# A change to a kernel

A Trainium2 kernel in raw Bass. Each change is traced through the code before it is run; then its result is given, and at the end why.

## The inputs

From the reference program:

~~~python
D_MODEL = 1024
BATCH = 1
SEQ = 512
DEPTH = 2
DEC_BATCH = 8
DEC_SEQ = 1
PAST_LEN = 256
PAGE_SIZE = 128
N_A = DEPTH // 2
N_B = DEPTH - N_A
HEAD_DIM = 64
N_HEADS = D_MODEL // (2 * HEAD_DIM)
QK_DIM = N_HEADS * 2 * HEAD_DIM
V_DIM = N_HEADS * 2 * HEAD_DIM
D_FF = ((8 * D_MODEL // 3 + 255) // 256) * 256
CONV_WIDTH = 31
ROPE_THETA = 10000.0
Q_BLOCK = 128
EPS = 1e-6
LAMBDA_STD = 0.1
kernel_name = "yoco_conformer_diffattn_step"
_drawn_inputs = setup_inputs
def setup_inputs(seed: int = 0) -> dict:
    key = jax.random.key(seed)
    ks = jax.random.split(key, 32)
    n_pages = PAST_LEN // PAGE_SIZE
    n_pool = (DEC_BATCH * n_pages * 5) // 4
    f32 = jnp.float32
    nrm = lambda k, shape, s: jax.random.normal(k, shape, f32) * s
    gain = lambda k, shape: 1.0 + 0.02 * jax.random.normal(k, shape, f32)
    page_table = jax.random.permutation(ks[5], n_pool)[:DEC_BATCH * n_pages]
    page_table = page_table.reshape(DEC_BATCH, n_pages).astype(jnp.int32)
    return {
        "x_prompt": nrm(ks[0], (BATCH, SEQ, D_MODEL), 1.0),
        "x_sample": nrm(ks[1], (DEC_BATCH, DEC_SEQ, D_MODEL), 1.0),
        "state_conv": nrm(ks[2], (N_A, DEC_BATCH, CONV_WIDTH - 1, D_MODEL), 0.5),
        "cache_k": nrm(ks[3], (n_pool, PAGE_SIZE, N_HEADS, 2 * HEAD_DIM), 1.0),
        "cache_v": nrm(ks[4], (n_pool, PAGE_SIZE, N_HEADS, 2 * HEAD_DIM), 1.0),
        "page_table": page_table,
        "norm_ffn": gain(ks[6], (DEPTH, 2, D_MODEL)),
        "ffn_w_in": nrm(ks[7], (DEPTH, 2, D_MODEL, 2 * D_FF), D_MODEL ** -0.5),
        "ffn_w_out": nrm(ks[8], (DEPTH, 2, D_FF, D_MODEL), D_FF ** -0.5),
        "norm_mix": gain(ks[9], (DEPTH, D_MODEL)),
        "conv_w_in": nrm(ks[10], (N_A, D_MODEL, 2 * D_MODEL), D_MODEL ** -0.5),
        "conv_b_in": nrm(ks[11], (N_A, 2 * D_MODEL), 0.02),
        "conv_dw": nrm(ks[12], (N_A, CONV_WIDTH, D_MODEL), CONV_WIDTH ** -0.5),
        "conv_dw_b": nrm(ks[13], (N_A, D_MODEL), 0.02),
        "conv_ln_g": gain(ks[14], (N_A, D_MODEL)),
        "conv_ln_b": nrm(ks[15], (N_A, D_MODEL), 0.02),
        "conv_w_out": nrm(ks[16], (N_A, D_MODEL, D_MODEL), D_MODEL ** -0.5),
        "conv_b_out": nrm(ks[17], (N_A, D_MODEL), 0.02),
        "kv_norm": gain(ks[18], (D_MODEL,)),
        "w_kv": nrm(ks[19], (D_MODEL, QK_DIM + V_DIM), D_MODEL ** -0.5),
        "w_q": nrm(ks[20], (N_B, D_MODEL, QK_DIM), D_MODEL ** -0.5),
        "lambda_q1": nrm(ks[21], (N_B, HEAD_DIM), LAMBDA_STD),
        "lambda_k1": nrm(ks[22], (N_B, HEAD_DIM), LAMBDA_STD),
        "lambda_q2": nrm(ks[23], (N_B, HEAD_DIM), LAMBDA_STD),
        "lambda_k2": nrm(ks[24], (N_B, HEAD_DIM), LAMBDA_STD),
        "subln_g": gain(ks[25], (N_B, 2 * HEAD_DIM)),
        "w_o": nrm(ks[26], (N_B, V_DIM, D_MODEL), V_DIM ** -0.5),
        "norm_final": gain(ks[27], (D_MODEL,)),
    }
def setup_inputs(seed=0):
    import zlib
    import numpy as np
    out = dict(_drawn_inputs(seed))
    spreads = {}
    factors = {'norm_ffn': 3.76,
     'norm_mix': 2.667,
     'conv_b_in': 2.754,
     'conv_ln_g': 3.259,
     'conv_ln_b': 2.867,
     'kv_norm': 2.906,
     'lambda_q1': 4.077,
     'lambda_k1': 6.874,
     'subln_g': 41.346,
     'norm_final': 9.702,
     'conv_b_out': 5.392}
    for name, (base, spread) in spreads.items():
        noise = np.random.default_rng([zlib.crc32(name.encode()), seed]).standard_normal(out[name].shape)
        drawn = base * np.exp(spread * noise) if base else spread * noise
        out[name] = __import__('jax').numpy.asarray(drawn.astype(out[name].dtype))
    for name, factor in factors.items():
        out[name] = (out[name] * factor).astype(out[name].dtype)
    return out
~~~

## The kernel

This version passes the check below. Parts that the changes do not touch are left out, as marked.

~~~python
import math
from contextlib import ExitStack
import numpy as np
import concourse.bass as bass
from concourse import mybir
from concourse.alu_op_type import AluOpType as ALU
F32 = mybir.dt.float32
F32R = mybir.dt.float32r
BF16 = mybir.dt.bfloat16
I32 = mybir.dt.int32
ACT = mybir.ActivationFunctionType
AX = mybir.AxisListType
P = 128
D = 1024
KD = D // P
SEQ = 512
NS = 8
T = SEQ + NS
HALF = T // 2
# ... lines 20 to 23 left out
CW = 31
# ... lines 25 to 30 left out
LAM_INIT = 0.8 - 0.6 * math.exp(-0.3 * 1)
# ... lines 32 to 35 left out
PAIRS = KD // 2
ITEMS = 7
GW = 2 * P
NEG = -1.0e30
# ... lines 40 to 47 left out
C_ID, C_ROT, C_MASK, C_PAIR, C_EVEN, C_ODD = 0, P, 2 * P, 3 * P, 3 * P + HD, 3 * P + HD + 1
NCST = C_ODD + 1
# ... lines 50 to 52 left out
STEPS_OF = (B11, B21, T3, N2, N1, T4, B22)
# ... lines 54 to 58 left out
    def __init__(self, kind, tiles, chunks, weights, f=0, part=0):
        self.kind, self.tiles, self.chunks, self.weights, self.f, self.part = kind, tiles, chunks, weights, f, part
        self.groups = PARTS[part] // 2 if kind == "up" else chunks // 4
        self.items = ITEMS * self.groups if kind == "up" else chunks
        self.final = kind in ("conv_out", "o") or kind == "down" and part == len(PARTS) - 1
        self.chunk0 = self.unit0 = self.pair0 = self.h0 = self.group0 = self.set = self.next = self.prev = None
# ... lines 65 to 80 left out
        made = []
        for part, n in enumerate(PARTS):
# ... lines 83 to 85 left out
    phases = (ffn(0) + [Phase("conv_in", KD, 2 * KD, pair(c_in[0])), Phase("conv_out", KD, KD, square(c_out[0]))]
              + ffn(1) + [Phase("k", KD, KD, square(w_kv[:, 0:D])), Phase("v", KD, KD, square(w_kv[:, D:2 * D]))]
              + ffn(2) + [Phase("q", KD, KD, square(w_q[0])), Phase("o", KD, KD, square(w_o[0]))] + ffn(3))
    item = unit = pairs = h = sets = group = 0
    for ph in phases:
        ph.chunk0, ph.unit0, ph.pair0, ph.h0, ph.group0 = item, unit, pairs, h, group
# ... lines 92 to 101 left out
        if ph.kind in ("conv_in", "k", "q") or ph.kind == "up" and ph.part == 0:
            ph.set = sets
            sets += 1
        elif ph.kind in ("v", "up"):
# ... lines 106 to 109 left out
def trunk(nc, xT, vec_d, cst_d, rope_d, lam_d, stateT, state, cache_k, cache_v, pages, w_in, w_out, c_in, c_out,
          w_kv, w_q, w_o, y_d, conv_d, new_state_d, k_d, v_d, vs_d):
    q_dram = nc.dram_tensor("q_dram", (NS, D), F32, kind="Internal").ap()
    phases = plan(w_in, w_out, c_in, c_out, w_kv, w_q, w_o)
    KIND = {}
    for ph in phases:
        KIND.setdefault(ph.kind, []).append(ph)
    last_phase = phases[-1]
    with ExitStack() as ctx:
        def sb(name, shape, dt=F32):
            return ctx.enter_context(nc.sbuf_tensor(name, shape, dt))
        def sem(name):
            return ctx.enter_context(nc.semaphore(name))
# ... lines 123 to 134 left out
        h_hi = place("h_hi", [P, KF, T], F32R)
        h_lo = place("h_lo", [P, KF, T], F32R)
# ... lines 137 to 140 left out
        rstd = place("rstd", [P, T])
        acc = place("acc", [P, T])
        sq = place("sq", [P, 2, T])
        t_gate = place("t_gate", [P, 2, T])
        t_act = place("t_act", [P, 2, T])
        t_out = place("t_out", [P, 2, T])
        vec = place("vec", [P, NVEC])
        cst = place("cst", [P, NCST])
        ones_d = place("ones_d", [P, P])
        ident_b = place("ident_b", [P, P], BF16)
        mask_b = place("mask_b", [P, P], BF16)
# ... lines 152 to 154 left out
        sub_g = place("sub_g", [P, 1])
        lam_s = place("lam_s", [1, 8])
# ... lines 157 to 172 left out
        XG, HH, HL = where["xg_hi"][0], where["h_hi"][0], where["h_lo"][0]
        room = MIX * T * 4
        def over(base, size, items):
            made, at = [], base
            for name, shape in items:
                made.append(place(name, shape, at=at))
                at = where[name][1]
            assert at <= base + size, (items, at - base - size)
            return made
        lam_row, lam_prod = over(XG + 60320, 2080, [("lam_row", [1, 4, HD]), ("lam_prod", [1, 2, HD])])
# ... lines 183 to 201 left out
        class Room:
            def __init__(self, name, combos_at, raw_at, up_at, hi_at, lo_at):
# ... lines 204 to 210 left out
                self.h_lo = put("hs_lo", [P, KD, T], lo_at, F32R)
        low = Room("low", 0, 79040, 103616, 62400, 108160)
# ... lines 213 to 218 stand in the diff
        K_SLOTS = [page[:, i, :] for i in range(4)]
        V_FIRST = [page[:, 4, :], page[:, 5, :], spare[:, 0, :], spare[:, 1, :], page_4[:, :]]
        V_ALL = K_SLOTS + V_FIRST
        BATCH = NS // 2
        ps_all = ctx.enter_context(nc.psum_tensor("ps_all", [P, 8, 512], F32))
# ... lines 224 to 230 stand in the diff
        s1_added, s2_added, s3_added, s4_added = ([sem(f"s{k}_added{i}") for i in range(2)] for k in range(1, 5))
        p1_copied, taken, gate_made, h_made = sem("p1_copied"), sem("taken"), sem("gate_made"), sem("h_made")
# ... lines 233 to 235 left out
        weights_ready = sem("weights_ready")
        chunk_used = sem("chunk_used")
        drained = sem("drained")
        act_done = sem("act_done")
        h_hi_made = sem("h_hi_made")
        h_ready = sem("h_ready")
        xg_hi_made = sem("xg_hi_made")
        xg_ready = sem("xg_ready")
# ... lines 244 to 249 left out
        rstd_made = sem("rstd_made")
        inputs = sem("inputs")
        in_rope = [sem("in_rope_k"), sem("in_rope_q")]
        const_done = sem("const_done")
        mask_made = sem("mask_made")
        lam_step = sem("lam_step")
# ... lines 256 to 260 left out
        v_copied = sem("v_copied")
        vs_copied = sem("vs_copied")
        k_out, kv_out = sem("k_out"), sem("kv_out")
        out_done = sem("out_done")
# ... lines 265 to 275 left out
        x_in = [sem(f"x_in{i}") for i in range(4)]
# ... lines 277 to 312 left out
        N_IN = 16 * 3
        N_K_OUT, N_KV_OUT = 16 * KD, 16 * (KD + 1)
        N_OUT = 16 * (KD + 2)
        block = ctx.enter_context(nc.Block())
# ... lines 317 to 323 left out
        W11, S1, W22, S3, W12 = range(5)
        BLOCK_OF = (W11, W12, S3, W11, S1, W22, W12)
        FREED_BY = {S3: 2, S1: 4, W22: 5, W11: 6, W12: 6}
        raw_loads = []
        filled = [0] * 10
        need = [0] * 10
        landed = {}
        for ph in phases:
# ... lines 332 to 349 stand in the diff
            return raw[:, s, 0:width] if s < 4 else rooms[ph.f].raw[:, s - 4, 0:width]
        def adds_of(ph, g):
            second = in_second(ph, g)
# ... lines 353 to 356 left out
        def sums_of(ph, g, i):
            return ITEMS * (ph.group0 + g) + TAKEN_BY[i]
# ... lines 359 to 364 stand in the diff
            return vec[:, at:at + 1]
# ... lines 366 to 370 left out
        SET_AFTER = {("down", 0): 1, ("conv_out", 0): 2, ("down", 1): 3, ("down", 2): 5, ("o", 0): 6, ("down", 3): None}
        READY_BEFORE = {}
        COPIED_BEFORE = {}
        ready = copied = 0
# ... lines 375 to 378 left out
        SUMS_BEFORE = {("down", 0): KD, ("conv_out", 0): 2 * KD, ("down", 1): 3 * KD, ("down", 2): 4 * KD,
# ... lines 380 to 386 stand in the diff
        Q0 = KIND["q"][0].unit0
# ... lines 388 to 415 left out
        def fresh(ph):
            return ph.kind in ("conv_in", "k", "q") or ph.kind == "up" and ph.part == 0 and ph.f != 2
        def store_pairs(engine, half, pairs):
            cols = slice(half * HALF, (half + 1) * HALF)
            for i in pairs:
                engine.wait_ge(final_done[half], 2 * i + 2)
                engine.dma_start(y_d[:, 2 * i:2 * i + 2, cols], x[:, 2 * i:2 * i + 2, cols]).then_inc(out_done, 16)
# ... lines 423 to 434 stand in the diff
                sp.dma_start(past[m % 4], stateT[:, m]).then_inc(in_past, 16)
# ... lines 436 to 447 left out
            def load_v_page(i):
# ... lines 449 to 451 left out
                if before is not None:
                    sp.wait_ge(v_page_used, before + 1)
                sp.dma_start(V_ALL[slot], page_of(i, cache_v)).then_inc(v_page_full[slot], 16)
            first = phases[0]
# ... lines 456 to 464 stand in the diff
            load(first, 3)
            load(first, 4)
            for m in range(4):
                load_past(m)
            for ph in phases:
# ... lines 470 to 488 left out
                else:
                    if ph.kind == "up" and ph.part == 0 and ph.f == 1:
                        sp.wait_ge(h_ready, ph.h0)
# ... lines 492 to 498 stand in the diff
                        for m in range(4, KD):
                            load_past(m)
            store_pairs(sp, 0, range(KD // 2))
            store_pairs(sp, 1, (1, 3))
            sp.wait_ge(k_out, N_K_OUT)
            sp.wait_ge(kv_out, N_KV_OUT)
# ... lines 505 to 510 stand in the diff
                tiles = tiles or range(ph.tiles)
                pe.wait_ge(weights_ready, n + 1)
                if c < 2 and ph.prev.kind == "up":
                    last = ph.prev.groups - 1
                    pe.wait_ge(taken, sums_of(ph.prev, last, 4 if c else 5 if last % 2 == 0 else 3))
                elif u >= 2:
                    pe.wait_ge(drained, u - 1)
                opening = (c == 0 or c == 1 and ph.kind == "conv_out") and ph.kind != "v"
                for k in tiles:
                    if k in between:
# ... lines 521 to 527 stand in the diff
                        hi, lo, ready = h_hi[:, MIX + k], h_lo[:, MIX + k], (o_lo_made, HEADS + 1 if 1 in halves else k + 1)
                    else:
                        hi, lo, ready = xg_hi[:, k], xg_lo[:, k], (xg_ready, READY_BEFORE[ph.set] + k + 1)
                    if opening or ph.kind == "o" and c < 2:
                        pe.wait_ge(*ready)
                    for i, (w, m) in enumerate(((w_hi, hi), (w_hi, lo), (w_lo, hi))):
                        for s in halves:
                            mm = nc.tensor.matmul(unit[slot][:, s, :], w[:, ring, k * P:(k + 1) * P],
                                                  m[:, s * HALF:(s + 1) * HALF], start=k == 0 and i == 0,
                                                  stop=k == ph.tiles - 1 and i == 2)
                if halves[-1] == 1 and tiles[-1] == ph.tiles - 1:
                    mm.then_inc(chunk_used, 1)
                elif ph is last_phase and c == KD - 1:
                    mm.then_inc(half_used, 1)
            def product(ph, g, i, q, pairs=range(PAIRS)):
                n, room = ph.chunk0 + ITEMS * g + i, rooms[ph.f]
                bank, ring = bank_of(g, i) + q, n % RING
                if pairs[0] == 0 and q == 0:
# ... lines 546 to 549 left out
                    elif i < 4 and g:
# ... lines 551 to 556 stand in the diff
                    if g == 0 and ph.part == 0:
                        pe.wait_ge(xg_ready, READY_BEFORE[ph.set] + j + 1 + (SEGMENT_OF[i] if j == PAIRS - 1 else 0))
                    hi, lo = room.x_hi[:, j, STEPS_OF[i], :], room.x_lo[:, j, STEPS_OF[i], :]
# ... lines 560 to 596 left out
            def variance(sums, free, stat):
                if not free:
                    pe.wait_ge(const_done, 3)
                pe.wait_ge(summed, sums)
                if free:
                    pe.wait_ge(*free)
                for s in range(2):
                    mm = nc.tensor.matmul(stat[:, s, :], ones_d[:, :], acc[:, s * HALF:(s + 1) * HALF], start=True, stop=True)
                mm.then_inc(var_done, 1)
# ... lines 606 to 759 left out
            for ph in phases:
# ... lines 761 to 769 left out
                def up():
                    for g in range(ph.groups):
                        if g == 0 and ph.part == 0:
# ... lines 773 to 778 left out
# ... lines 779 to 804 stand in the diff
                        elif ph.kind == "o" and c < 2:
                            chunk(ph, c, halves=(1,))
# ... lines 807 to 832 left out
        def _(act):
            def round_hi(n):
                item = items[n]
                ph, width = item.ph, (item.ph.tiles if item.ph.kind != "up" else KD) * P
                if item.i is None:
                    s, full = landed[n]
                    src = raw_of(ph, s, width)
                    act.wait_ge(raw_full[s], full)
                else:
                    g, second = item.group - ph.group0, in_second(ph, item.group - ph.group0)
                    src = block_of(ph, g, BLOCK_OF[item.i])
                    if item.i in (0, 1, 5):
                        s, full = landed[item.group, BLOCK_OF[item.i]]
                        act.wait_ge(raw_full[s], full)
                    else:
                        act.wait_ge({2: s3_added, 3: s2_added, 4: s1_added, 6: s4_added}[item.i][second], adds_of(ph, g))
                if n >= RING:
                    act.wait_ge(chunk_used, n - RING + 1)
                nc.scalar.activation(w_hi[:, n % RING, 0:width], src, ACT.Copy).then_inc(hi_made, 1)
            def step(n):
                if n + 2 < len(items):
                    round_hi(n + 2)
# ... lines 855 to 869 stand in the diff
                    copy_x(s, m)
                    if m % 2:
                        combos_hi(s, j, 0, 7, 4, 2)
                elif m % 2 == 0:
                    copy_x(s, m)
                    combos_hi(s, j, *SEGMENTS[0], 0, 1)
                else:
                    copy_x(s, m)
                    combos_hi(s, j, *SEGMENTS[1], 0, 2)
                    combos_hi(s, j, *SEGMENTS[2], 2, 2)
                    combos_hi(s, j, *SEGMENTS[3], 3, 2)
                    combos_hi(s, j, *SEGMENTS[4], 4, 2)
# ... lines 882 to 892 left out
            def first_square(m):
                if m >= 3:
                    act.wait_ge(summed, m - 1)
                nc.scalar.activation(sq[:, m % 2, :] if m else acc[:, :], x[:, m, :], ACT.Square).then_inc(squared, 1)
# ... lines 897 to 921 stand in the diff
                        act.wait_ge(v_turned, KD)
# ... lines 923 to 949 stand in the diff
                    act.wait_ge(half_added, half + 1)
                    nc.scalar.activation(sq[:, 1, cols], x[:, KD - 1, cols], ACT.Square).then_inc(half_squared, 1)
# ... lines 952 to 955 left out
            def residual(ph):
# ... lines 957 to 964 left out
                for m in range(KD):
                    final = m == KD - 1
                    if final and ph is last_phase:
# ... lines 968 to 975 stand in the diff
                    else:
                        act.wait_ge(drained, ph.unit0 + m + 1)
                    if s in (2, 6):
                        if m == 0 and s == 2:
                            act.wait_ge(out_done, 16 * 2)
                        pair_hi(s, m)
# ... lines 982 to 989 stand in the diff
                    nc.scalar.activation(t_act[:, q, :], t_gate[:, q, :], ACT.Sigmoid, bias=col("b_in", KD + 2 * g + q)
                                         ).then_inc(act_done, 1)
# ... lines 992 to 1163 left out
        def _(dve):
# ... lines 1165 to 1170 left out
            def split_lo(n):
                item = items[n]
                ph, width = item.ph, (item.ph.tiles if item.ph.kind != "up" else KD) * P
                if item.i is None:
                    src = raw_of(ph, landed[n][0], width)
                else:
                    src = block_of(ph, item.group - ph.group0, BLOCK_OF[item.i])
                dve.wait_ge(hi_made, n + 1)
                nc.vector.tensor_tensor(w_lo[:, n % RING, 0:width], src, w_hi[:, n % RING, 0:width], ALU.subtract
                                        ).then_inc(weights_ready, 1)
            def step(n):
                if n + 2 < len(items):
                    split_lo(n + 2)
            def ahead(ph, g, c):
# ... lines 1185 to 1191 stand in the diff
                    i = nc.vector.tensor_tensor(st[:, T3, :], st[:, B22, :], st[:, B12, :], ALU.subtract)
                elif what == N2:
                    dve.wait_ge(x_summed, done + 1)
                    i = nc.vector.scalar_tensor_tensor(st[:, N2, :], st[:, N1, :], -1.0, st[:, B22, :], ALU.mult, ALU.subtract)
                else:
                    dve.wait_ge(x_summed, done + 3)
                    i = nc.vector.scalar_tensor_tensor(st[:, T4, :], st[:, N2, :], -1.0, st[:, B21, :], ALU.mult, ALU.subtract)
                i.then_inc(x_summed, 1)
# ... lines 1200 to 1206 stand in the diff
                if m % 2 == 0:
                    combine_x(s, j, N1)
# ... lines 1209 to 1220 stand in the diff
                        combos_lo(s, j, *SEGMENTS[i], PAIRS + i)
            def x_lo(s, m):
                dve.wait_ge(xg_hi_made, READY_BEFORE[s] + m + 1)
                nc.vector.scalar_tensor_tensor(at(xg_lo, m), at(x, m), gain(s, m), at(xg_hi, m), ALU.mult, ALU.subtract
                                               ).then_inc(xg_ready, 1)
            def rms(stat):
                made[0] += 1
                dve.wait_ge(rooted, made[0])
                link(nc.vector.scalar_tensor_tensor(halves(acc[:, :]), stat, EPS, halves(rstd[:, :]), ALU.add, ALU.mult))
                link(nc.vector.scalar_tensor_tensor(acc[:, :], acc[:, :], -0.5, rstd[:, :], ALU.mult, ALU.mult))
                nc.vector.scalar_tensor_tensor(rstd[:, :], acc[:, :], 1.5, rstd[:, :], ALU.add, ALU.mult).then_inc(rstd_made, 1)
                dve.wait_ge(rstd_made, made[0])
# ... lines 1233 to 1235 left out
            def first_sum(m):
                dve.wait_ge(squared, m + 1)
# ... lines 1238 to 1261 stand in the diff
                nc.vector.scalar_tensor_tensor(pairco[:, :], cst[:, C_ODD:C_ODD + 1], neglam[:, :], cst[:, C_EVEN:C_EVEN + 1],
# ... lines 1263 to 1271 left out
            def up(ph):
# ... lines 1273 to 1290 left out
                def up_first(g):
                    add(g, 6, room.up[:, :, first], room.up[:, :, first], 5, 5)
# ... lines 1293 to 1343 stand in the diff
                    dve.wait_ge(chunk_used, ph.chunk0 + ph.chunks)
# ... lines 1345 to 1356 left out
                    nc.vector.scalar_tensor_tensor(x[:, m, cols], x[:, m, cols], col("final", m), r, ALU.mult, ALU.mult
                                                   ).then_inc(final_done[half], 1)
            def residual(ph):
                key = (ph.kind, ph.f)
                s = SET_AFTER[key]
                for m in range(KD):
                    n = ph.chunk0 + m
                    if ph is last_phase and m == KD - 1:
# ... lines 1365 to 1372 stand in the diff
                        scaled(tm, m % 2).then_inc(drained, 1)
# ... lines 1374 to 1379 left out
                        nc.vector.tensor_tensor(halves(xm), unit[m % 2], halves(xm), ALU.add).then_inc(drained, 1)
# ... lines 1381 to 1388 stand in the diff
                    if m == KD - 1:
# ... lines 1390 to 1393 left out
                        sums = SUMS_BEFORE[key] + KD
# ... lines 1395 to 1401 stand in the diff
                        x_lo(s, m)
# ... lines 1403 to 1426 left out
                def gate(g, q):
                    dve.wait_ge(chunk_used, ph.chunk0 + 4 * g + 2 * q + 1)
                    scaled(t_gate[:, q, :], 0).then_inc(drained, 1)
                    ahead(ph, g, 2 * q)
# ... lines 1431 to 1512 left out
                    attention(ph, sine)
# ... lines 1514 to 1519 stand in the diff
# ... lines 1520 to 1825 left out
    cst = np.concatenate([np.eye(P, dtype=f32), rot, np.where(i[None, :] > i[:, None], NEG, 0.0).astype(f32),
                          (i[:, None] // 2 == np.arange(HD)[None, :]).astype(f32),
                          (i[:, None] % 2 == 0).astype(f32), (i[:, None] % 2 == 1).astype(f32)], axis=1)
# ... lines 1829 to 1862 left out
~~~

## The check

Each version is built for the chip and then run in the instruction-level simulator with its race detector on. The run must end, and the outputs must be finite and agree with the reference within bounds. A version can fail by a data race, a semaphore race, a deadlock, NaN or inf, wrong values, a read of memory that it has not written, or a refusal by the build. The simulator fills memory that was never written with NaN and refuses most reads of bytes that still belong to an earlier tile. The race detector takes semaphore waits and drains, with what follows from them, as order. Queue order serves between TensorE's matmuls and transposes, except in the row-tile case below; on another engine it does not order a compute instruction's write after an earlier compute instruction's read, whatever the distance. It also counts as data races, when nothing orders them, two engines on one PSUM bank and 32-partition quadrant, reads included; two matmuls from different row tiles of one tiling mode into one bank and quadrant; and two Pool instructions in which different Q7 cores both read or both write the same 16 partitions, the cores being counted from each operand's start partition. A wait on an engine's compute instruction covers its earlier compute instructions. Most reads of SBUF or PSUM bytes last written under another tensor's name are refused, padding included.

## Change 1, to the kernel above

~~~diff
--- before.py
+++ after.py
@@ -213,6 +213,10 @@
         high = Room("high", 66560, 0, 24576, 33280, 49920)
         rooms = (low, low, high, low)
         stage, = over(where["t_act"][0], 4 * T * 4, [("stage", [P, 8, HALF])])
+        stage_2, = over(XG + 108160, KD * T * 4, [("stage_2", [P, 8, HALF])])
+        w12_first, = over(XG + 62464, KD * P * 4, [("w12_first", [P, KD * P])])
+        def stage_of(s, j):
+            return stage_2 if s == 0 and j % 2 else stage
         own, dec_o, dec_sq, dec_n, z_dec = over(where["sq"][0], T * 4, [
             (n, [P, HD]) for n in ("own", "dec_o", "dec_sq", "dec_n")] + [("z_dec", [P, NS, HEADS, 2])])
         at_dec = [place("at_dec0", [P, NS * HD], at=where["acc"][0]), place("at_dec1", [P, NS * HD], at=where["sq"][0] + T * 4)]
@@ -224,7 +228,7 @@
         unit = [ps_all[:, 2 * s:2 * s + 2, 0:HALF] for s in range(2)]
         ps_stat = ps_all[:, 4:6, 0:HALF]
         ps_rot = ps_all[:, 6:8, 0:HALF]
-        ps_stat_up = ps_all[:, 6:8, 0:HALF]
+        ps_stat_up = ps_all[:, 0:2, 0:HALF]
         def halves(ap):
             return ap.rearrange("p (a b) -> p a b", a=2)
         raw_full = [sem(f"raw_full{s}") for s in range(10)]
@@ -332,18 +336,18 @@
             of_phase = []
             for g in range(ph.groups if ph.kind == "up" else 0):
                 first_in = ph.group0 + g == 0 or ph.kind == "up" and ph.f == 2 and ph.part == 0 and g == 0
-                for blk in (W11, S3, S1, W22, W12) if first_in else (S3, S1, W22, W11, W12):
+                for blk in (W11, W12, S3, S1, W22) if first_in else (S3, S1, W22, W11, W12):
                     s = blk + 5 * in_second(ph, g)
                     filled[s] += 16
                     landed[ph.group0 + g, blk] = (s, filled[s])
                     a, b = {W11: (0, 0), W12: (0, 1), W22: (1, 1), S1: (1, 0), S3: (1, 0)}[blk]
-                    of_phase.append((s, need[s], ph.weights(g, a, b)))
+                    of_phase.append((s, need[s], ph.weights(g, a, b), g, blk))
                     need[s] = ph.chunk0 + ITEMS * g + FREED_BY[blk] + 1
             for c in range(ph.chunks):
                 s = c % 4
                 filled[s] += 16
                 landed[ph.chunk0 + c] = (s, filled[s])
-                of_phase.append((s, need[s], ph.weights(c)))
+                of_phase.append((s, need[s], ph.weights(c), None, None))
                 need[s] = ph.chunk0 + c + 1
             raw_loads.append(of_phase)
         def raw_of(ph, s, width=KD * P):
@@ -359,6 +363,8 @@
         def ffn_of(s):
             return {0: 0, 2: 1, 4: 2, 6: 3}[s]
         def block_of(ph, g, block):
+            if ph.f == 2 and ph.part == 0 and g == 0 and block == W12:
+                return w12_first[:, :]
             return raw_of(ph, block + 5 * in_second(ph, g))
         def col(name, i):
             at = VEC[name] + i
@@ -380,7 +386,7 @@
                        ("o", 0): 5 * KD, ("down", 3): 6 * KD}
         SQUARES_BEFORE = {key: n + KD * (key != ("down", 0)) for key, n in SUMS_BEFORE.items()}
         MID_DVE = 10
-        EARLY = 5
+        EARLY = 7
         FFN_GROUPS = sum(PARTS) // 2
         LN_DIRECT = 4
         ln_sq = [tile[:, i, :] for tile in (sq, t_out, t_gate, t_act) for i in range(2)]
@@ -423,12 +429,13 @@
         @block.sync
         def _(sp):
             def load(ph, n):
-                s, after, block = raw_loads[phases.index(ph)][n]
+                s, after, source, g, block = raw_loads[phases.index(ph)][n]
                 if after:
                     sp.wait_ge(weights_ready, after)
-                width = GW if ph.kind == "up" else P
-                sp.dma_start(raw_of(ph, s, ph.tiles * P if ph.kind != "up" else KD * P).rearrange("p (k c) -> p k c", c=width),
-                             block).then_inc(raw_full[s], 16)
+                if ph.kind == "up":
+                    sp.dma_start(block_of(ph, g, block).rearrange("p (k c) -> p k c", c=GW), source).then_inc(raw_full[s], 16)
+                else:
+                    sp.dma_start(raw_of(ph, s, ph.tiles * P).rearrange("p (k c) -> p k c", c=P), source).then_inc(raw_full[s], 16)
             def load_past(m):
                 if m >= 4:
                     sp.wait_ge(state_added, m - 3)
@@ -456,9 +463,8 @@
             sp.dma_start(vec[:, :], vec_d).then_inc(vec_in, 16)
             for i in range(PAIRS):
                 sp.dma_start(x[:, 2 * i:2 * i + 2, :], xT[:, 2 * i:2 * i + 2, :]).then_inc(x_in[i], 16)
-                if i < 2:
+                if i < 3:
                     load(first, i)
-            load(first, 2)
             sp.dma_start(cst[:, :], cst_d).then_inc(inputs, 16)
             sp.dma_start(lam_row[0:1, :, :], lam_d).then_inc(inputs, 16)
             sp.dma_start(pages_s[0:1, :], pages).then_inc(inputs, 16)
@@ -492,7 +498,7 @@
                     if ph.kind == "up" and ph.part == 0 and ph.f == 3:
                         sp.wait_ge(chunk_used, ph.prev.chunk0 + 1)
                     for c in range(5 if ph is first else 0, n):
-                        if ph.kind == "up" and ph.part == 0 and ph.f == 2 and c == 4:
+                        if ph.kind == "up" and ph.part == 0 and ph.f == 2 and c == 5:
                             sp.wait_ge(chunk_used, ph.chunk0)
                         load(ph, c)
                     if ph.kind == "up" and ph.part == 1 and ph.f == 0:
@@ -505,6 +511,7 @@
             sp.wait_ge(out_done, N_OUT)
         @block.tensor
         def _(pe):
+            pe.wait_ge(const_done, 3)
             def chunk(ph, c, between=(), tiles=None, halves=(0, 1)):
                 n, u, slot = ph.chunk0 + c, ph.unit0 + c, c % 2
                 ring = n % RING
@@ -521,7 +528,7 @@
                         between[k]()
                     if ph.kind == "down":
                         room = rooms[ph.f]
-                        hi, lo, ready = room.h_hi[:, k], room.h_lo[:, k], (h_ready, ph.h0 - ph.tiles + k + 1)
+                        hi, lo, ready = room.h_hi[:, k], room.h_lo[:, k], (h_ready, ph.h0 - ph.tiles + k // 2 * 2 + 2)
                     elif ph.kind == "conv_out":
                         hi, lo, ready = h_hi[:, MIX + k], h_lo[:, MIX + k], (h_ready, ph.h0 - KD + k + 1)
                     elif ph.kind == "o":
@@ -551,6 +558,8 @@
                         pe.wait_ge(taken, sums_of(ph, g - 1, (5, 4, 6, 5)[i]) if i else sums_of(ph, g - 1, 3))
                     elif i == 5:
                         pe.wait_ge(p1_copied, ph.group0 + g + 1)
+                        if g == 0 and fresh(ph):
+                            pe.wait_ge(rstd_made, made + 1)
                     elif i in (4, 6):
                         pe.wait_ge(taken, sums_of(ph, g, 1 if i == 4 else 2))
                 for j in pairs:
@@ -779,26 +788,31 @@
                             for i in range(2):
                                 for q in range(2):
                                     product(ph, g, i, q, late)
-                            if fresh(ph):
-                                variance(sums, (rstd_made, made) if made else None, ps_stat_up)
                         else:
                             for i in range(2):
                                 for q in range(2):
                                     product(ph, g, i, q)
                         for i in range(2, ITEMS):
-                            if i == 3 and g == 0 and ph.part == 0:
-                                pe.wait_ge(rstd_made, made + fresh(ph))
-                                if ph.f == 2:
-                                    pe.wait_ge(v_copied, KD)
+                            if i == 3 and g == 0 and fresh(ph):
+                                variance(sums, (p1_copied, ph.group0 + 1), ps_stat_up)
+                            elif i == 3 and g == 0 and ph.part == 0:
+                                pe.wait_ge(v_copied, KD)
                             for q in range(2):
                                 product(ph, g, i, q)
+                def down_ramp():
+                    early, late = range(ph.tiles - 2), range(ph.tiles - 2, ph.tiles)
+                    for tiles in (early, late):
+                        for c in range(2):
+                            chunk(ph, c, tiles=tiles)
                 def plain():
                     for c in range(ph.chunks):
                         if ph is last_phase and c == KD - 1:
                             for half in range(2):
                                 chunk(ph, c, {3: lambda: last_variance(sums + KD, 0)} if half else (), halves=(half,))
-                        elif ph.kind == "conv_out" and c < 2:
-                            if c == 0:
+                        elif ph.kind in ("conv_out", "down") and c < 2:
+                            if c == 0 and ph.kind == "down":
+                                down_ramp()
+                            elif c == 0:
                                 ramp()
                         elif c == 0 and fresh(ph):
                             chunk(ph, c, {EARLY: lambda: variance(sums, (rstd_made, made), ps_stat)})
@@ -855,15 +869,17 @@
             def ahead(ph, g, c):
                 step(ph.chunk0 + 4 * g + c)
             def copy_x(s, m):
-                if m % 2 == 0 and m:
-                    act.wait_ge(xg_ready, READY_BEFORE[s] + m // 2)
+                stage, apart = stage_of(s, m // 2), 2 if s == 0 else 1
+                if m % 2 == 0 and m >= 2 * apart:
+                    act.wait_ge(xg_ready, READY_BEFORE[s] + m // 2 - apart + 1)
                 to = stage[:, B11:B11 + 2, :] if m % 2 == 0 else stage[:, B21:B21 + 2, :]
                 nc.scalar.activation(to, halves(x[:, m, :]), ACT.Copy, scale=gain(s, m)).then_inc(x_copied, 1)
             def combos_hi(s, j, first, end, sums, copies):
                 act.wait_ge(x_copied, COPIED_BEFORE[s] + 2 * j + copies)
                 if sums:
                     act.wait_ge(x_summed, 2 * COPIED_BEFORE[s] + 4 * j + sums)
-                nc.scalar.activation(rooms[ffn_of(s)].x_hi[:, j, first:end, :], stage[:, first:end, :], ACT.Copy).then_inc(xg_hi_made, 1)
+                nc.scalar.activation(rooms[ffn_of(s)].x_hi[:, j, first:end, :], stage_of(s, j)[:, first:end, :], ACT.Copy
+                                     ).then_inc(xg_hi_made, 1)
             def pair_hi(s, m):
                 j = m // 2
                 if j < PAIRS - 1:
@@ -897,25 +913,37 @@
             act.wait_ge(const_done, 3)
             load_log_exp()
             act.wait_ge(vec_in, 16)
-            for m in range(KD):
-                if m % 2 == 0:
-                    act.wait_ge(x_in[m // 2], 16)
-                pair_hi(0, m)
-                if m == 1:
-                    round_hi(0)
+            act.wait_ge(x_in[0], 16)
+            copy_x(0, 0)
+            copy_x(0, 1)
+            act.wait_ge(x_in[1], 16)
+            copy_x(0, 2)
+            copy_x(0, 3)
+            combos_hi(0, 0, 0, 7, 4, 2)
+            round_hi(0)
+            combos_hi(0, 1, 0, 7, 4, 2)
+            act.wait_ge(x_in[2], 16)
+            pair_hi(0, 4)
+            pair_hi(0, 5)
             round_hi(1)
-            for m in range(KD):
-                first_square(m)
-            act.wait_ge(inputs, N_IN)
-            nc.scalar.activation(ident_b[:, :], cst[:, C_ID:C_ID + P], ACT.Copy).then_inc(mask_made, 1)
-            nc.scalar.activation(mask_b[:, :], cst[:, C_MASK:C_MASK + P], ACT.Copy).then_inc(mask_made, 1)
-            act.wait_ge(lam_step, 2)
-            nc.scalar.activation(lam_s[0:1, 2:4], lam_s[0:1, 0:2], ACT.Exp).then_inc(lam_step, 1)
-            act.dma_start(new_state_d, state[:, 1:CW - 1, :]).then_inc(out_done, 16)
+            act.wait_ge(x_in[3], 16)
+            pair_hi(0, 6)
+            pair_hi(0, 7)
+            def first_work(i):
+                if i < 2:
+                    for m in range(4 * i, 4 * i + 4):
+                        first_square(m)
+                elif i == 2:
+                    act.wait_ge(inputs, N_IN)
+                    nc.scalar.activation(ident_b[:, :], cst[:, C_ID:C_ID + P], ACT.Copy).then_inc(mask_made, 1)
+                    nc.scalar.activation(mask_b[:, :], cst[:, C_MASK:C_MASK + P], ACT.Copy).then_inc(mask_made, 1)
+                    act.wait_ge(lam_step, 2)
+                    nc.scalar.activation(lam_s[0:1, 2:4], lam_s[0:1, 0:2], ACT.Exp).then_inc(lam_step, 1)
+                    act.dma_start(new_state_d, state[:, 1:CW - 1, :]).then_inc(out_done, 16)
             def up(ph):
                 def copy_p1(g):
                     act.wait_ge(chunk_used, ph.chunk0 + ITEMS * g + 1)
-                    act.wait_ge(gate_made, ph.group0 + g)
+                    act.wait_ge(gate_made, 2 * (ph.group0 + g))
                     if g == 0 and ph.part:
                         act.wait_ge(x_made, KD * (len(PARTS) * ph.f + ph.part))
                     elif g == 0 and ph.f == 2:
@@ -923,27 +951,35 @@
                         act.wait_ge(vs_copied, KD)
                     b = bank_of(g, 0)
                     nc.scalar.activation(t_gate[:, :, HALF:T], ps_all[:, b:b + 2, 0:HALF], ACT.Copy).then_inc(p1_copied, 1)
-                def silu(g):
-                    act.wait_ge(gate_made, ph.group0 + g + 1)
-                    nc.scalar.activation(t_act[:, :, :], t_act[:, :, :], ACT.Silu).then_inc(act_done, 2)
-                def hidden_hi(g):
-                    act.wait_ge(h_made, ph.group0 + g + 1)
+                def silu(g, cols=slice(0, T), made=2):
+                    act.wait_ge(gate_made, 2 * (ph.group0 + g) + (1 if cols.start == 0 and made == 1 else 2))
+                    nc.scalar.activation(t_act[:, :, cols], t_act[:, :, cols], ACT.Silu).then_inc(act_done, made)
+                def hidden_hi(g, cols=slice(0, T), made=2):
+                    act.wait_ge(h_made, 2 * (ph.group0 + g) + (1 if cols.start == 0 and made == 1 else 2))
                     if ph.f == 2 and ph.part == 0 and g == 0:
                         act.wait_ge(kv_out, N_KV_OUT)
-                    nc.scalar.activation(rooms[ph.f].h_hi[:, 2 * g:2 * g + 2, :], t_out[:, :, :], ACT.Copy).then_inc(h_hi_made, 2)
+                    nc.scalar.activation(rooms[ph.f].h_hi[:, 2 * g:2 * g + 2, cols], t_out[:, :, cols], ACT.Copy
+                                         ).then_inc(h_hi_made, made)
+                first, second, last = slice(0, HALF), slice(HALF, T), ph.groups - 1
                 for g in range(ph.groups):
                     for i in range(ITEMS):
                         step(ph.chunk0 + ITEMS * g + i)
+                        if ph is phases[0] and g == 0:
+                            first_work(i)
                         if g and i == 1:
                             silu(g - 1)
                         elif g and i == 2:
                             hidden_hi(g - 1)
-                        elif not g and i == 1 and fresh(ph):
+                        elif not g and i == 3 and fresh(ph):
                             root(ps_stat_up)
+                        elif g == last and i == 4:
+                            silu(g, first, 1)
+                        elif g == last and i == 6:
+                            hidden_hi(g, first, 1)
                         if i == 1:
                             copy_p1(g)
-                silu(ph.groups - 1)
-                hidden_hi(ph.groups - 1)
+                silu(last, second, 1)
+                hidden_hi(last, second, 1)
             def last_root():
                 for half in range(2):
                     cols = slice(half * HALF, (half + 1) * HALF)
@@ -968,8 +1004,7 @@
                         act.wait_ge(summed, sums + m - 1)
                         last_root()
                         continue
-                    if not final:
-                        step(ph.chunk0 + m)
+                    step(ph.chunk0 + m)
                     act.wait_ge(summed, sums + m - 1)
                     if ph.kind == "down":
                         act.wait_ge(x_made, KD * (len(PARTS) * ph.f + ph.part) + m + 1)
@@ -982,8 +1017,6 @@
                     elif s is not None:
                         nc.scalar.activation(at(xg_hi, m), at(x, m), ACT.Copy, scale=gain(s, m)).then_inc(xg_hi_made, 1)
                     nc.scalar.activation(sq[:, m % 2, :], at(x, m), ACT.Square).then_inc(squared, 1)
-                    if final:
-                        step(ph.chunk0 + m)
             def conv_in(ph):
                 def sigmoid(g, q):
                     act.wait_ge(drained, ph.unit0 + 4 * g + 2 * q + 1)
@@ -1185,7 +1218,7 @@
                 step(ph.chunk0 + 4 * g + c)
             def combine_x(s, j, what):
                 dve.wait_ge(x_copied, COPIED_BEFORE[s] + 2 * j + (1 if what == N1 else 2))
-                st, done = stage, 2 * COPIED_BEFORE[s] + 4 * j
+                st, done = stage_of(s, j), 2 * COPIED_BEFORE[s] + 4 * j
                 if what == N1:
                     i = nc.vector.tensor_tensor(st[:, N1, :], st[:, B11, :], st[:, B12, :], ALU.subtract)
                 elif what == T3:
@@ -1200,7 +1233,7 @@
             def combos_lo(s, j, first, end, count):
                 dve.wait_ge(xg_hi_made, READY_BEFORE[s] + count)
                 room = rooms[ffn_of(s)]
-                nc.vector.tensor_tensor(room.x_lo[:, j, first:end, :], stage[:, first:end, :], room.x_hi[:, j, first:end, :],
+                nc.vector.tensor_tensor(room.x_lo[:, j, first:end, :], stage_of(s, j)[:, first:end, :], room.x_hi[:, j, first:end, :],
                                         ALU.subtract).then_inc(xg_ready, 1)
             def pair_sums(s, m):
                 j = m // 2
@@ -1209,12 +1242,14 @@
                 else:
                     for what in (T3, N2, T4):
                         combine_x(s, j, what)
+            def pair_before_lo(s, m):
+                if m and m % 2 == 0:
+                    combos_lo(s, m // 2 - 1, 0, 7, m // 2)
             def pair_lo(s, m):
                 j = m // 2
                 if j < PAIRS - 1:
-                    if m % 2:
-                        combos_lo(s, j, 0, 7, j + 1)
-                elif m % 2 == 0:
+                    return
+                if m % 2 == 0:
                     combos_lo(s, j, *SEGMENTS[0], PAIRS)
                 else:
                     for i in range(1, len(SEGMENTS)):
@@ -1238,24 +1273,34 @@
                 if m >= 2:
                     dve.wait_ge(summed, m)
                 nc.vector.tensor_tensor(acc[:, :], acc[:, :], sq[:, m % 2, :], ALU.add).then_inc(summed, 2 if m == 1 else 1)
-            for m in range(KD):
+            for m in range(4):
+                pair_sums(0, m)
+            combos_lo(0, 0, 0, 7, 1)
+            split_lo(0)
+            combos_lo(0, 1, 0, 7, 2)
+            pair_sums(0, 4)
+            pair_sums(0, 5)
+            combos_lo(0, 2, 0, 7, 3)
+            split_lo(1)
+            for m in (6, 7):
                 pair_sums(0, m)
                 pair_lo(0, m)
-                if m == 1:
-                    split_lo(0)
-            split_lo(1)
-            for m in range(1, KD):
-                first_sum(m)
-            dve.wait_ge(inputs, N_IN)
-            nc.vector.tensor_tensor(lam_prod[0:1, :, :], lam_row[0:1, 0:4:2, :], lam_row[0:1, 1:4:2, :], ALU.mult
-                                    ).then_inc(lam_step, 1)
-            dve.wait_ge(lam_step, 1)
-            nc.vector.tensor_reduce(lam_s[0:1, 0:2], lam_prod[0:1, :, :], AX.X, ALU.add).then_inc(lam_step, 1)
+            def first_work(i):
+                if i < 2:
+                    for m in range(4 * i, 4 * i + 4):
+                        if m:
+                            first_sum(m)
+                elif i == 2:
+                    dve.wait_ge(inputs, N_IN)
+                    nc.vector.tensor_tensor(lam_prod[0:1, :, :], lam_row[0:1, 0:4:2, :], lam_row[0:1, 1:4:2, :], ALU.mult
+                                            ).then_inc(lam_step, 1)
+                    dve.wait_ge(lam_step, 1)
+                    nc.vector.tensor_reduce(lam_s[0:1, 0:2], lam_prod[0:1, :, :], AX.X, ALU.add).then_inc(lam_step, 1)
+                    nc.vector.tensor_scalar(sub_g[:, :], col("sub", 0), 1.0 - LAM_INIT, None, ALU.mult)
             def lambda_sum():
                 dve.wait_ge(lam_step, 3)
                 nc.vector.tensor_scalar(lam_s[0:1, 4:5], lam_s[0:1, 3:4], lam_s[0:1, 2:3], LAM_INIT, ALU.subtract, ALU.subtract
                                         ).then_inc(lam_step, 1)
-            nc.vector.tensor_scalar(sub_g[:, :], col("sub", 0), 1.0 - LAM_INIT, None, ALU.mult)
             def spread_lambda():
                 dve.wait_ge(lam_step, 5)
                 link(nc.vector.tensor_scalar(neglam[:, :], ps_all[:, 7, 300:301], float(D), None, ALU.mult))
@@ -1293,51 +1338,67 @@
                 def gate_second(g):
                     dve.wait_ge(taken, sums_of(ph, g, 4))
                     add(g, 7, t_gate[:, :, second], t_gate[:, :, second], 6, 6)
-                def gate(g):
-                    dve.wait_ge(taken, sums_of(ph, g, 6))
-                    nc.vector.tensor_tensor(t_act[:, :, :], t_gate[:, :, :], rstd[:, :].unsqueeze(1).broadcast_to([P, 2, T]), ALU.mult
-                                            ).then_inc(gate_made, 1)
-                def hidden(g):
-                    dve.wait_ge(act_done, ph.pair0 + 2 * g + 2)
+                def gate(g, cols=slice(0, T), made=2):
+                    dve.wait_ge(taken, sums_of(ph, g, 1 if cols.start == 0 and made == 1 else 6))
+                    nc.vector.tensor_tensor(t_act[:, :, cols], t_gate[:, :, cols],
+                                            rstd[:, cols].unsqueeze(1).broadcast_to([P, 2, cols.stop - cols.start]), ALU.mult
+                                            ).then_inc(gate_made, made)
+                def hidden(g, cols=slice(0, T), made=2):
+                    dve.wait_ge(act_done, ph.pair0 + 2 * g + (1 if cols.start == 0 and made == 1 else 2))
                     dve.wait_ge(h_hi_made, ph.h0 + 2 * g)
-                    nc.vector.scalar_tensor_tensor(t_out[:, :, :], room.up[:, :, :], -1.0, t_act[:, :, :], ALU.mult, ALU.mult
-                                                   ).then_inc(h_made, 1)
-                def hidden_lo(g):
-                    dve.wait_ge(h_hi_made, ph.h0 + 2 * g + 2)
-                    nc.vector.tensor_tensor(room.h_lo[:, 2 * g:2 * g + 2, :], t_out[:, :, :], room.h_hi[:, 2 * g:2 * g + 2, :],
-                                            ALU.subtract).then_inc(h_ready, 2)
+                    dve.wait_ge(taken, sums_of(ph, g, 5))
+                    nc.vector.scalar_tensor_tensor(t_out[:, :, cols], room.up[:, :, cols], -1.0, t_act[:, :, cols], ALU.mult, ALU.mult
+                                                   ).then_inc(h_made, made)
+                def hidden_lo(g, cols=slice(0, T), made=2):
+                    dve.wait_ge(h_hi_made, ph.h0 + 2 * g + (1 if cols.start == 0 and made == 1 else 2))
+                    nc.vector.tensor_tensor(room.h_lo[:, 2 * g:2 * g + 2, cols], t_out[:, :, cols],
+                                            room.h_hi[:, 2 * g:2 * g + 2, cols], ALU.subtract).then_inc(h_ready, made)
+                last = ph.groups - 1
                 for g in range(ph.groups):
-                    n = ph.chunk0 + ITEMS * g
+                    n, opening = ph.chunk0 + ITEMS * g, ph is phases[0] and g == 0
                     step(n)
+                    if opening:
+                        first_work(0)
                     if g:
                         gate_second(g - 1)
                         gate(g - 1)
                     step(n + 1)
+                    if opening:
+                        first_work(1)
                     if g:
                         hidden(g - 1)
-                    elif fresh(ph):
-                        rms(ps_stat_up)
                     step(n + 2)
-                    if g:
-                        hidden_lo(g - 1)
-                    step(n + 3)
-                    if ph is phases[0] and g == 0:
-                        lambda_sum()
+                    if opening:
+                        first_work(2)
                     if ph.f == 2 and ph.part == 0 and g == 0:
                         dve.wait_ge(v_turned, KD)
                         dve.wait_ge(vs_copied, KD)
                     gate_first(g)
+                    if g:
+                        hidden_lo(g - 1)
+                    step(n + 3)
+                    if opening:
+                        lambda_sum()
+                    if g == last:
+                        gate(g, first, 1)
                     step(n + 4)
+                    if g == 0 and fresh(ph):
+                        rms(ps_stat_up)
                     thirds(g)
                     step(n + 5)
                     up_second(g)
+                    if g == last:
+                        up_first(g)
+                        hidden(g, first, 1)
                     step(n + 6)
-                    up_first(g)
-                g = ph.groups - 1
-                gate_second(g)
-                gate(g)
-                hidden(g)
-                hidden_lo(g)
+                    if g == last:
+                        hidden_lo(g, first, 1)
+                    else:
+                        up_first(g)
+                gate_second(last)
+                gate(last, second, 1)
+                hidden(last, second, 1)
+                hidden_lo(last, second, 1)
             def last_half(ph, half):
                 cols = slice(half * HALF, (half + 1) * HALF)
                 if half:
@@ -1365,8 +1426,9 @@
                         last_half(ph, 0)
                         last_half(ph, 1)
                         continue
-                    if m < KD - 1:
-                        step(n)
+                    step(n)
+                    if s in (2, 6):
+                        pair_before_lo(s, m)
                     dve.wait_ge(chunk_used, n + 1)
                     xm, tm = at(x, m), t_gate[:, m % 2, :]
                     if ph.kind == "down":
@@ -1381,8 +1443,6 @@
                     if ph.f == 0 and ph.kind == "down" and ph.part < 2 and m < 4:
                         past_taps(4 * ph.part + m)
                     if not ph.final:
-                        if m == KD - 1:
-                            step(n)
                         continue
                     if s in (2, 6):
                         pair_sums(s, m)
@@ -1395,7 +1455,6 @@
                         dve.wait_ge(squared, SQUARES_BEFORE[key] + KD)
                         dve.wait_ge(summed, sums - 1)
                         nc.vector.tensor_tensor(acc[:, :], acc[:, :], sq[:, m % 2, :], ALU.add).then_inc(summed, 1)
-                        step(n)
                     elif s in (2, 6):
                         pair_lo(s, m)
                     elif s is not None:
@@ -1514,6 +1573,7 @@
             def v(ph):
                 for m in range(KD):
                     step(ph.chunk0 + m)
+                    pair_before_lo(4, m)
                     pair_sums(4, m)
                     pair_lo(4, m)
                     dve.wait_ge(chunk_used, ph.chunk0 + m + 1)
~~~

### Trace

1. Hunks in order.
- stage_2 at XG+108160 (8320 B), w12_first at XG+62464 (4096 B) and stage_of are added.
- ps_stat_up goes from banks 6-7 to banks 0-1.
- First-group load order becomes W11, W12, S3, S1, W22; load tuples gain g and blk; block_of routes one W12 to w12_first.
- EARLY is 7; SP loads use block_of, and the f==2 hold moves from load 4 to load 5.
- PE: const_done at the start, h_ready rounded up to pairs, item 5 waits for rstd_made, variance before item 3, down_ramp.
- ACT and DVE: alternating stage in set 0, first_work inside group 0, gate_made and h_made counted by 2, last group in column halves, `step` moved up, `combos_lo` delayed by one m.

2. Sizes. T=520 and HALF=260. A [P,8,HALF] fp32 tile is 8320 B, so stage_2 spans 108160..116480, within the 16640 B allowed. The low room puts h_lo at 108160, so stage_2 lies over h_lo tiles 0-3. Could group 0's `hidden_lo` write while stage_2 is still read? ACT's read posts xg_hi_made, for which DVE waits in `combos_lo`. DVE's read posts xg_ready, for which PE waits in group 0's items, the last part in item 5. `hidden_lo` follows chunk_used through gate, silu and h_hi_made. The overlap is ordered.

3. Set 0 stage reuse. ACT copies m=0..3, then rounds pair 0 after x_copied 2 and x_summed 4, and pair 1 after 4 and 8. DVE makes x_summed 1..8 from x_copied 1..4 alone. `copy_x(0,4)` waits for xg_ready 2-2+1=1, which is `combos_lo` of pair 0, the last reader of stage. `copy_x(0,6)` waits for 2, the last reader of stage_2. DVE's N1 write for pair 2 waits for x_copied 5, behind that same wait, so its own earlier read is ordered by a semaphore. Only m>=4 waits; m=2 writes the other buffer. There is no cycle: `round_hi(0)` and `split_lo(0)` sit between pairs 0 and 1 on both engines.

4. Sets 2, 4 and 6 keep one stage. `copy_x(s,2)` waits for base+1. DVE reaches it in `pair_before_lo(s,2)`, after `step`, whose hi_made comes from ACT's `step` for m=2, printed ahead of `pair_hi` in residual. ACT's wait for drained is met after `pair_before_lo`. The m=6 and m=7 work still covers pair 3 by segments; pair 2 is done at m=6. The ACT body for v is left out.

5. Squares moved into group 0. ACT squares 0..3 after `step` 0; square 3 needs summed 2, given by `first_sum(1)`, which adds 2. Square 4 needs 3; square 7 needs 6, given by `first_sum(5)`. DVE sums reach 8 after `step(n+1)`. PE asks for the sums only before item 3, so items 0-2 supply the chunk_used that `round_hi` needs. The mask copies and lam_step 2 and 3 pair up at i=2, and `lambda_sum` comes after `step(n+3)`. No circular wait arises.

6. ps_stat_up in banks 0-1. Does variance hit item 0's product? Item 5 waited only on p1_copied, so it already reuses item 0's bank, and ACT's copy is its last reader. Variance waits for `(p1_copied, ph.group0 + 1)`. Item 5 now waits for rstd_made made+1, after ACT's root and DVE's rms have read the statistic. ACT's root comes after `step` 3; DVE's rms after `step(n+4)` needs hi_made from ACT `step` 4, which needs at most item 4 used if RING is 2. Item 4 needs taken 1, from `gate_first`, which now runs before `step(n+3)`. All of this precedes item 5, so it closes without deadlock.

7. The item 3 wait is removed. For fresh phases PE waits for summed, which covers earlier DVE reads of banks 6-7. For f==2 it waits for v_copied KD; older DVE reads of ps_rot are covered by the drained waits of the v chunks.

8. Counters. `copy_p1` waits for 2*(group0+g). Full groups add 2 to gate_made, act_done, h_made, h_hi_made and h_ready; the last group adds 1+1. Every threshold is +1 for the first half and +2 for the second or the full width. Totals per group agree.

9. Last group on DVE. `gate(g, first, 1)` writes t_act, read by `hidden(g-1)`. `hidden_lo(g-1)` stands between them and waits for h_hi_made, for which ACT waited on h_made. `hidden(g, first, 1)` writes t_out, read on DVE by `hidden_lo(g-1)`: its act_done wait leads to silu, to gate_made of a gate issued after `hidden_lo(g-1)`. Ordered. It also needs up's first half: `up_first` is issued first and `taken, sums_of(ph, g, 5)` waits for it. The second half comes from `up_second`, earlier in taken. `gate_second` and the final calls keep the taken order.

10. Last group on ACT: silu at i=4 needs a gate issued after DVE `step(n+3)`; hidden_hi at i=6 needs hidden issued after DVE `step(n+5)`. ACT has passed those steps. DVE's `step(n+6)` precedes `hidden_lo`, and ACT's `step` 6 precedes hidden_hi. No cycle.

11. down_ramp with 8 tiles: chunk 0 k=0..5, chunk 1 k=0..5, then k=6,7 of each. Only c==0 waits on h_ready, but it runs ahead in both passes. k=6 and 7 wait for the full h0, so a half-finished pair is not read. The chunks use banks 0-1 and 2-3, `start` falls only at k==0, and chunk_used is posted in chunk order. Both accumulation groups are open at once but in different banks; the Trainium skill's page "PSUM — Partial Sum Buffer" limits a `first_mm` clear to its own bank.

12. Moved `step` at m=7: it rounds the next phase's item 1. Its load waits are on weights_ready already reached, h_ready before conv_out, or o's first chunk. For f==2, W12 is now load 1, ahead of the hold at load 5. No cycle.

13. w12_first spans 62464..66560, the tail of the high room's h_lo (49920..66560). Its readers on ACT and DVE are items 1 and 6 of group 0; `hidden_lo` writes tiles 6-7 only in group 3. Both readers use block_of. The hold now falls on group 1, whose rooms.raw lies over xg_hi at XG+0, so v is finished first. What else lives at 62464 during k and v, and how Pool addresses W12, are in left-out lines; nothing printed shows a clash. lam_row ends at 62400. Earlier f=1 reads of that area precede the SP's weights_ready wait inside v.

14. EARLY=7: variance runs before k=7 and needs the sums and an earlier rstd_made, which do not depend on this chunk. const_done on PE comes from setup work. sub_g reads vec after x_copied has passed vec_in.

15. Weighing: no printed line gives a fault. The riskiest new accesses are the w12_first load during v, whose neighbours are partly unseen, and the statistic in banks 0-1, closed by the p1_copied wait and item 5's rstd_made wait. The forecast is that the version passes.

Verdict before the run: it passes the check (chance of passing: 70 in 100).

### Result

The version passed the check. It also gave the right result on a Trainium2 chip.

## Why change 1 passed

A near version failed with a data race:

~~~text
RaceCondition: Single-core race (core 0)
WRITE(raw_more_high_124) without proper synchronization with prior op READ(xg_lo_50) which is PE instruction #7752, but this WRITE is only synchronized with PE instructions through #7691. The current op is SDMA packets on HWDGE queue of SP (qSPDynamicHW) engines 0,1,2,3,4,5,6,7,8,9,10,11,12,13,14,15 (#219 on engine 0).
Prior Instruction I-9916 :  PE Matmult out=[dt.float32@ps_all_set:[[4096, 128], [1, 260]]] in=[dt.float32r@xg_lo_50_set+520:[[4160, 128], [1, 260]], dt.float32r@w_hi_55_set+128:[[3072, 128], [1, 128]]] start_tensor_calc=False stop_tensor_calc=False tile_size=(128, 128) tile_position=(0, 0) 
[cut]
~~~

From that version to this one:

~~~diff
--- before.py
+++ after.py
@@ -499,4 +499,6 @@
                         sp.wait_ge(chunk_used, ph.prev.chunk0 + 1)
                     for c in range(5 if ph is first else 0, n):
+                        if ph.kind == "up" and ph.part == 0 and ph.f == 2 and c == 5:
+                            sp.wait_ge(chunk_used, ph.chunk0)
                         load(ph, c)
                     if ph.kind == "up" and ph.part == 1 and ph.f == 0:
~~~

The easiest place to break is the prefetch for the `up` phase with `ph.f == 2`, issued while `v` may still be multiplying `xg_hi` and `xg_lo`. Slots from 4 upward resolve to `rooms[ph.f].raw`, and the high room puts its `raw` at offset 0, within the XG area.

The change orders the first group as `W11, W12, S3, S1, W22`. Four blocks use slots 0 to 3 of `raw`. W12, slot 4, is sent by `block_of` to `w12_first`, bytes 62464 to 66560. The first five loads therefore avoid the room's `raw`. Load 5 opens group 1, and `if ... c == 5: sp.wait_ge(chunk_used, ph.chunk0)` holds it until every earlier chunk is used.

The near version lacks exactly this condition. Its SP DMA writes `raw_more_high_124` while PE #7752 may still read `xg_lo_50`; SP was ordered only through PE #7691. The `weights_ready` waits of `load` show that the split weights are ready, not that later matmuls have read the activations. The deciding rule, from the stated check, is that semaphore waits and drains give the order; the message shows it applied. That the load is group 1's is likely, since `in_second` is left out. The chip result is for the passing version; the near version on a chip is not run.

The trace in hindsight. Step 13 decided it: "The hold now falls on group 1", with `v` finished first. It named `xg_hi`; the message shows that the overwrite also reaches `xg_lo`.

False details: step 13, "lam_row ends at 62400": that is the bound of the reserved room; with a head size of 64, `lam_row` takes 1024 bytes from 60320. Step 8, "Every threshold is +1 for the first half and +2": `hidden` waits for `h_hi_made` at `ph.h0 + 2 * g` in both halves.

Steps 6, 7, 9 and 12 rest partly on left-out bank, TAKEN_BY or load lines, and step 13 on unseen neighbours of `w12_first`. The simulator pass settles these doubts for the checker only; the chip run adds just a right result. Step 6's RING doubt is harmless: the printed `w_hi` row of 3072 elements, over 1024 per slot, gives three.

To carry over. When a weight prefetch is reordered or moved earlier, find the first load whose slot overlays activations still being multiplied, and check that a wait on their consumers, not only on weight-slot reuse, stands before it.
